# A change to a kernel

A Trainium2 kernel in raw Bass. Each change is traced through the code before it is run; then its result is given, and at the end why.

## The inputs

From the reference program:

~~~python
D_MODEL = 1024
BATCH = 1
SEQ = 128
DEPTH = 1
DEC_BATCH = 1
DEC_SEQ = 512
PAST_LEN = 256
GRID_W = 64
GLA_HEADS = 4
GLA_DK = 64
GLA_DV = 128
GLA_QK = GLA_HEADS * GLA_DK
GLA_V = GLA_HEADS * GLA_DV
GLA_LOWRANK = 16
GLA_GATE_NORM = 16.0
GLA_CHUNK = 64
NA_HEADS = 8
NA_HD = 64
NA_W = NA_HEADS * NA_HD
NA_WIN_ROWS = 8
NA_WIN_COLS = 16
D_FF = 2816
CONV_W = 3
EPS = 1e-6
Q_BLOCK = 128
IN_SIZES = (GLA_QK, GLA_QK, GLA_V, GLA_V, GLA_LOWRANK, GLA_LOWRANK, NA_W, NA_W, NA_W, D_MODEL, D_MODEL)
D_IN = sum(IN_SIZES)
kernel_name = 'hybrid_gla_natten_prefix_dit_step'
_drawn_inputs = setup_inputs
def setup_inputs(seed: int = 0) -> dict:
    key = jax.random.key(seed)
    ks = jax.random.split(key, 28)
    nrm = lambda kk, shape, s=1.0: jax.random.normal(kk, shape, jnp.float32) * s
    gain = lambda kk, shape: 1.0 + 0.02 * jax.random.normal(kk, shape, jnp.float32)
    L = DEPTH
    return {
        'x_prompt': nrm(ks[0], (BATCH, SEQ, D_MODEL)),
        'x_sample': nrm(ks[1], (DEC_BATCH, DEC_SEQ, D_MODEL)),
        'c': nrm(ks[2], (DEC_BATCH, D_MODEL)),
        'cache_na_k': nrm(ks[3], (DEC_BATCH, L, PAST_LEN, NA_HEADS, NA_HD)),
        'cache_na_v': nrm(ks[4], (DEC_BATCH, L, PAST_LEN, NA_HEADS, NA_HD)),
        'state_gla_fwd': nrm(ks[5], (DEC_BATCH, L, GLA_HEADS, GLA_DK, GLA_DV), 2.0),
        'state_gla_bwd': nrm(ks[6], (DEC_BATCH, L, GLA_HEADS, GLA_DK, GLA_DV), 2.0),
        'c_ctx': nrm(ks[7], (D_MODEL,)),
        'w_ada': nrm(ks[8], (L, D_MODEL, 6 * D_MODEL), 0.3 * D_MODEL ** -0.5),
        'b_ada': nrm(ks[9], (L, 6 * D_MODEL), 0.02),
        'g_norm_mix': gain(ks[10], (L, D_MODEL)),
        'w_in': nrm(ks[11], (L, D_MODEL, D_IN), D_MODEL ** -0.5),
        'w_alpha_fwd': nrm(ks[12], (L, GLA_LOWRANK, GLA_QK), GLA_LOWRANK ** -0.5),
        'b_alpha_fwd': nrm(ks[13], (L, GLA_QK), 0.1),
        'w_alpha_bwd': nrm(ks[14], (L, GLA_LOWRANK, GLA_QK), GLA_LOWRANK ** -0.5),
        'b_alpha_bwd': nrm(ks[15], (L, GLA_QK), 0.1),
        'g_gla_norm': gain(ks[16], (L, GLA_DV)),
        'g_q_norm': gain(ks[17], (L, NA_HD)),
        'g_k_norm': gain(ks[18], (L, NA_HD)),
        'rpb': nrm(ks[19], (L, NA_HEADS, 2 * NA_WIN_ROWS - 1, 2 * NA_WIN_COLS - 1), 0.1),
        'w_gla_o': nrm(ks[20], (L, GLA_V, D_MODEL), GLA_V ** -0.5),
        'w_na_o': nrm(ks[21], (L, NA_W, D_MODEL), NA_W ** -0.5),
        'w_out': nrm(ks[22], (L, D_MODEL, D_MODEL), D_MODEL ** -0.5),
        'g_norm_ffn': gain(ks[23], (L, D_MODEL)),
        'w_up': nrm(ks[24], (L, D_MODEL, 2 * D_FF), D_MODEL ** -0.5),
        'w_conv': nrm(ks[25], (L, CONV_W, 2 * D_FF), CONV_W ** -0.5),
        'b_conv': nrm(ks[26], (L, 2 * D_FF), 0.02),
        'w_down': nrm(ks[27], (L, D_FF, D_MODEL), D_FF ** -0.5),
    }
def setup_inputs(seed=0):
    import zlib
    import numpy as np
    out = dict(_drawn_inputs(seed))
    spreads = {}
    factors = {'cache_na_k': 8.0,
     'cache_na_v': 7.984,
     'state_gla_fwd': 8.0,
     'state_gla_bwd': 8.0,
     'g_gla_norm': 37.787,
     'g_q_norm': 8.0,
     'g_k_norm': 8.049,
     'rpb': 8.0,
     'w_na_o': 2.776,
     'g_norm_ffn': 8.0,
     'b_conv': 8.0}
    for name, (base, spread) in spreads.items():
        noise = np.random.default_rng([zlib.crc32(name.encode()), seed]).standard_normal(out[name].shape)
        drawn = base * np.exp(spread * noise) if base else spread * noise
        out[name] = __import__('jax').numpy.asarray(drawn.astype(out[name].dtype))
    for name, factor in factors.items():
        out[name] = (out[name] * factor).astype(out[name].dtype)
    return out
~~~

## The kernel

This version passes the check below. Parts that the changes do not touch are left out, as marked.

~~~python
from contextlib import ExitStack
import concourse.bass as bass
from concourse import mybir
P = 128
F32 = mybir.dt.float32
F32R = mybir.dt.float32r
U8 = mybir.dt.uint8
I32 = mybir.dt.int32
ACT = mybir.ActivationFunctionType
ALU = mybir.AluOpType
AX = mybir.AxisListType
D = 1024
NK = D // P
SAMPLE, CONTEXT = 512, 128
TOK = SAMPLE + CONTEXT
NT = TOK // P
HALF = TOK // 2
BANK = 512
PAST = 256
GH, DK, DV = 4, 64, 128
NH, HD = 8, 64
GRID_W, ROWS = 64, 8
GC = 16
# ... lines 24 to 32 left out
C_NA = C_GLA + 12
C_MG = C_NA + 12
# ... lines 35 to 38 left out
DOWN_K = [8, 7, 7]
ADA_FIRST = 16
ADA_GROUPS = (1024, 0, 1536, 512)
V_W0, V_BADA, V_GMIX, V_GFFN, V_BAF, V_BAB, V_GGLA, V_GQ, V_GK = 0, 44, 92, 100, 108, 110, 112, 113, 114
# ... lines 43 to 50 stand in the diff
                    g_ffn, w_up, w_conv, b_conv, w_down, tables, level_masks,
                    y_prompt, y_sample, new_k, new_v, new_sf, new_sb):
    with ExitStack() as ctx:
        base = 16512
        def at(name, offset, shape, dt=F32):
            return nc.alloc_sbuf_tensor_at(name, [P] + list(shape), dt, offset=base + offset)
        def sem(name):
            return ctx.enter_context(nc.semaphore(name))
        ident = at("ident", 0, [P])
# ... lines 60 to 67 left out
        one = at("one", 3680, [1])
# ... lines 69 to 77 left out
        R = H + 40960
# ... lines 79 to 93 left out
        kc_tok = at("kc_tok", R + 80896, [2, NH * HD])
        window = at("window", R + 0, [896])
        level_mask = at("level_mask", R + 3584, [N_LEVEL, P], U8)
        bias8 = at("bias8", R + 5120, [NH, 384])
        kcT = at("kcT", R + 17408, [4, PAST])
        vc = at("vc", R + 21504, [2, NH * HD])
        nqk = at("nqk", R + 25600, [8, TOK])
        nv_tok = at("nv_tok", R + 46080, [NT, NH * HD])
        v_tok = at("v_tok", R + 56320, [NT, GH * DV])
        lvl = at("lvl", R + 66560, [2, 4, TOK])
# ... lines 104 to 106 left out
        U = at("U", R + 97376, [12, TOK])
        A = at("A", R + 107616, [2, NT, 2, P])
        kt = at("kt", R + 97376, [2, NT, 256])
        S = at("S", R + 87040, [2, 4, 2, DV])
# ... lines 111 to 117 left out
        og_rs = at("og_rs", R + 112736, [2, TOK])
# ... lines 119 to 136 stand in the diff
        mix_lo = at("mix_lo", R + 20480, [NK, TOK], F32R)
# ... lines 138 to 158 left out
        PJ = ctx.enter_context(nc.psum_tensor("PJ", [P, 4 * BANK], F32))
        PA = ctx.enter_context(nc.psum_tensor("PA", [P, 4 * BANK], F32))
        def halves(ps, pair):
            return ps[:, pair * 2 * BANK:(pair + 1) * 2 * BANK].rearrange("p (b n) -> p b n", b=2)[:, :, 0:HALF]
        def by_half(t):
            return t.rearrange("p (b n) -> p b n", b=2)
# ... lines 165 to 168 left out
        past_in, mask_in = sem("past_in"), sem("mask_in")
# ... lines 170 to 179 left out
        kct_ps, kct_cp = sem("kct_ps"), sem("kct_cp")
# ... lines 181 to 184 left out
        tile_ready, tile_freed = sem("tile_ready"), sem("tile_freed")
# ... lines 186 to 189 left out
        lv_arg, lv_exp, lv_set, lv_ps, lv_cp = (sem(n) for n in (
            "lv_arg", "lv_exp", "lv_set", "lv_ps", "lv_cp"))
        kt_ps = sem("kt_ps")
        decay_set, s0_in, kv_ps, s_set, s_copied, s_stored = (sem(n) for n in (
            "decay_set", "s0_in", "kv_ps", "s_set", "s_copied", "s_stored"))
        gr_silu, o_ps, o_cp = sem("gr_silu"), sem("o_ps"), sem("o_cp")
# ... lines 196 to 206 stand in the diff
        ada2_hid, ada2_lod, ada2_used, ada2_rows, ada2_ps, ada2_cp, mod_all = (sem(n) for n in (
# ... lines 208 to 228 left out
        def _(sp):
# ... lines 230 to 260 left out
            with sp.Fori(0, 10) as i:
                chunk(1, 0, w_in_v, i * 256 + IN_NA, i * 2 + C_NA - 1)
                chunk(0, 0, w_in_v, i * 256 + (IN_NA + 128), i * 2 + C_NA)
# ... lines 264 to 270 stand in the diff
            for a in range(4):
                ada_rest_piece(a, ADA_FIRST * P)
            with sp.Fori(0, NK - 1) as j:
                chunk(1, 0, w_in_v, j * 128 + (IN_MNA + P), j * 2 + (C_POST + 1))
                sp.wait_ge(ada2_used, j * 4 + 2)
# ... lines 276 to 301 left out
        def _(pool):
            def lo(slot, ready, k=8):
# ... lines 304 to 315 stand in the diff
                src = rpb[0, :, ROWS - 1 - q:2 * ROWS - 1 - q, :].unsqueeze(0).to_broadcast([GC, NH, ROWS, 31])
                pool.dma_start(rpb_rows[q * GC:(q + 1) * GC, :, :, :], src).then_inc(rpb_in, 16)
                if q % 4 == 3:
                    lo(q // 4, q // 4 + 3)
# ... lines 320 to 341 left out
            for n in range(4):
                if n == 2:
                    pool.wait_ge(nvt_ps, NT)
                for x in range(2):
                    pool.tensor_tensor(qk_rs[n][:, x, :], nqk[:, n + 4 * x, :], nqk[:, n + 4 * x, :], ALU.mult)\
                        .then_inc(sq_set, 1)
# ... lines 348 to 359 stand in the diff
            with pool.Fori(0, NK) as j:
                lo(1, j * 2 + C_POST + 1)
                lo(0, j * 2 + C_POST + 2)
            with pool.Fori(0, 4) as j:
# ... lines 364 to 372 left out
        def _(pe):
            def project(slot, ready, hi, lo, ps, pair, k0=0, k1=8, w0=0, start=True, stop=True, done=None):
                if ready is not None:
                    pe.wait_ge(lo_done, ready)
                for k in range(k0, k1):
                    for b in range(2):
                        out = ps[:, (2 * pair + b) * BANK:(2 * pair + b) * BANK + HALF]
                        tok = slice(b * HALF, (b + 1) * HALF)
                        pe.matmul(out, whi[:, slot, w0 + k, :], hi(k)[:, tok], start=start and k == k0, stop=False)
                        pe.matmul(out, whi[:, slot, w0 + k, :], lo(k)[:, tok], start=False, stop=False)
                    for b in range(2):
                        out = ps[:, (2 * pair + b) * BANK:(2 * pair + b) * BANK + HALF]
                        tok = slice(b * HALF, (b + 1) * HALF)
                        mm = pe.matmul(out, wlo[:, slot, w0 + k, :], hi(k)[:, tok], start=False, stop=stop and k == k1 - 1)
                if done is not None:
                    mm.then_inc(done, 1)
# ... lines 389 to 397 left out
            for t in range(NT):
# ... lines 399 to 401 left out
                for f in range(NK):
# ... lines 403 to 413 stand in the diff
                    pe.wait_ge(rows_set, g - 1)
                pe.wait_ge(ada_in[g], 32)
                for q in range(2):
                    for j in range(4):
                        mm = pe.matmul(PA[32 * j:32 * j + 32, (g % 2) * BANK:(g % 2 + 1) * BANK], cond32[:, 4 * q + j, :],
                                       half[:, g % 2, 4 * q + j, :], start=q == 0, stop=q == 1)
                mm.then_inc(ada_ps, 1)
            def rows_to_columns(g):
# ... lines 422 to 425 left out
                mm.then_inc(mod_ps, 1)
            def modulation(out, w_hi, w_lo, q):
                for k in range(2):
                    pe.matmul(out, cond4[:, 2 * q + k, :], w_hi[:, k, :], start=q == 0 and k == 0, stop=False)
                    mm = pe.matmul(out, cond4[:, 2 * q + k, :], w_lo[:, k, :], start=False, stop=q == 3 and k == 1)
# ... lines 431 to 437 stand in the diff
                modulation_rows(2 * half_ + 1)
# ... lines 439 to 445 left out
                for n in range(2):
                    pe.wait_ge(lo_done, n + 1)
                    for k in range(4 * half_, 4 * half_ + 4):
# ... lines 449 to 455 stand in the diff
                if m >= 2:
                    pe.wait_ge(la_abs, m - 1)
                    pe.wait_ge(la_min, m - 1)
                for b in range(2):
                    mm = pe.matmul(PA[:, (m % 2) * 1024 + b * BANK:(m % 2) * 1024 + b * BANK + HALF],
# ... lines 461 to 469 left out
            def next_bank():
                n = bank_seq[0]
                bank_seq[0] += 1
                if n >= 4:
                    pe.wait_ge(lv_cp, n - 3)
                return (n % 4) * BANK
            def v_rows():
# ... lines 477 to 479 left out
                for t in range(NT):
                    at_ = next_bank()
                    for f in range(4):
                        tr = pe.transpose(PA[:, at_ + f * P:at_ + (f + 1) * P], U[:, 4 + f, t * P:(t + 1) * P], ident[:, :])
                    tr.then_inc(vt_ps, 1)
# ... lines 485 to 499 stand in the diff
                    for t0 in (0, 2, 4):
                        at_ = next_bank()
                        for t in range(t0, min(t0 + 2, NT)):
# ... lines 503 to 520 left out
            for s in range(4):
                for d in range(2):
                    t = NT - 1 if s == 3 else (s if d == 0 else 3 - s)
                    for hd in range(GH):
                        dt, r = hd // 2, hd % 2
                        o = s * BANK + d * 256 + dt * P
                        mm = pe.matmul(PA[64 * r:64 * r + 64, o:o + P],
                                       kt[:, d, t, dt * P + 64 * r:dt * P + 64 * r + 64],
                                       v_tok[:, t, hd * DV:(hd + 1) * DV], start=True, stop=True)
                mm.then_inc(kv_ps, 1)
# ... lines 531 to 554 stand in the diff
                if t == 4:
                    pe.wait_ge(nvt_cp, 1)
                for f in range(4):
                    tr = pe.transpose(PA[:, (t % 4) * BANK + f * P:(t % 4) * BANK + (f + 1) * P],
                                      nvraw[:, f, t * P:(t + 1) * P], ident[:, :])
                tr.then_inc(nvt_ps, 1)
            for n in range(4):
# ... lines 562 to 577 left out
                mm.then_inc(sq_ps, 1)
            pe.wait_ge(og_ln, 4)
            pe.wait_ge(sq_ln, 4)
            for f in range(4):
# ... lines 582 to 650 stand in the diff
            def rest(j, pieces_):
# ... lines 652 to 744 left out
        def _(act):
            def on_constant():
                act.wait_ge(const_set, 4)
            def hi(slot, loaded):
                act.wait_ge(raw_in[slot], loaded * 32)
                act.activation(whi[:, slot, :, :], wraw[:, slot, :, :], ACT.Copy).then_inc(hi_done, 1)
# ... lines 751 to 778 left out
            act.activation(x_rs[:, :], x_rs[:, :], ACT.Exp, scale=-0.5).then_inc(rs_done, 1)
            act.dma_start(window[:, :], tables[:, 384:384 + 896]).then_inc(mask_in, 16)
            act.dma_start(level_mask[:, :, :].bitcast(I32), level_masks).then_inc(mask_in, 16)
            for t in range(3):
# ... lines 783 to 795 stand in the diff
            for m in range(4):
                act.wait_ge(la_ps, m + 1)
                act.activation(by_half(la_e[:, m, :]), halves(PA, m % 2), ACT.Abs,
                               bias=vec[:, 0, V_BAF + m:V_BAF + m + 1]).then_inc(la_abs, 1)
# ... lines 800 to 812 left out
            for a in range(12):
# ... lines 814 to 832 left out
                if a == 9:
                    act.activation(decay[:, :, :], Y[:, :, :, P:P + 1].rearrange("p m t o -> p m (t o)"), ACT.Exp,
                                   scale=1.0 / 16).then_inc(decay_set, 1)
            act.wait_ge(s_copied, 1)
            for d, st in enumerate((new_sf, new_sb)):
# ... lines 838 to 845 stand in the diff
                                   .rearrange("p (t dt n) -> p t dt n", dt=2, n=P), ACT.Copy).then_inc(o_cp, 1)
                    g += 1
            act.wait_ge(o_cp, 6)
# ... lines 849 to 875 left out
            act.dma_start(new_v[0, 0].rearrange("s h d -> s (h d)"), nv_tok[:, NT - 1, :]).then_inc(nv_stored, 16)
            act.wait_ge(og_lod, GH)
            act.wait_ge(ko_ps, 1)
# ... lines 879 to 916 stand in the diff
                act.activation(ada_rest_hi[:, a % 2], ada_rest[:, a], ACT.Copy).then_inc(ada2_hid, 1)
            act.preload_act_table_set("sigmoid_and_others")
            with act.Fori(0, NK) as j:
                on_constant()
                act.wait_ge(gate_cp, NK)
# ... lines 922 to 1003 left out
        def _(dve):
            def bc(ap, shape):
                return ap.to_broadcast(shape)
            def on_constant():
                dve.wait_ge(const_set, 4)
# ... lines 1009 to 1120 left out
            def args(n):
# ... lines 1122 to 1144 left out
                else:
# ... lines 1146 to 1151 left out
                    else:
                        dve.tensor_tensor(q, bc(yb[:, :, P:P + 1], [P, 2 * NT, P]), yb[:, :, 0:P], ALU.subtract)
                        dve.tensor_copy(k, yb[:, :, 0:P]).then_inc(lv_arg, 1)
            def decayed(n):
# ... lines 1156 to 1165 stand in the diff
                            PA[:, bank():bank() + nt * 256].rearrange("p (m n) -> p m n", n=P)))
            dve.tensor_scalar(lvl[:, 0, 0:2, :], U[:, 0:2, :], 2.0, None, ALU.mult)
            dve.tensor_copy(lvl[:, 0, 2:4, :], U[:, 2:4, :]).then_inc(lv_set, 1)
# ... lines 1169 to 1207 left out
            for hd in range(GH):
# ... lines 1209 to 1212 left out
                dve.tensor_tensor(oT[:, hd, :], oT[:, hd, :], U[:, 8 + hd, :], ALU.mult).then_inc(og_g, 1)
                dve.wait_ge(sq_rs, hd + 1)
                for x, g in ((0, V_GQ), (1, V_GK)):
                    dve.scalar_tensor_tensor(out=nqk[:, hd + 4 * x, :], in0=nqk[:, hd + 4 * x, :], scalar=vec[:, 0, g:g + 1],
                                             in1=qk_rs[hd][:, x, :], op0=ALU.mult, op1=ALU.mult).then_inc(nqk_set, 1)
# ... lines 1218 to 1272 stand in the diff
                    dve.tensor_tensor(ada_rest_lo[:, a], ada_rest[:, a], ada_rest_hi[:, a % 2].bitcast(F32), ALU.subtract)\
# ... lines 1274 to 1373 left out
    col = p % GC
    for at_, first, group, offsets in ((384, 1, None, (-1, 0, 1)), (768, 0, 0, (0, 1)), (1024, 3, 3, (-1, 0))):
# ... lines 1376 to 1406 left out
~~~

## The check

Each version is built for the chip and then run in the instruction-level simulator with its race detector on. The run must end, and the outputs must be finite and agree with the reference within bounds. A version can fail by a data race, a semaphore race, a deadlock, NaN or inf, wrong values, a read of memory that it has not written, or a refusal by the build. The simulator fills memory that was never written with NaN and refuses most reads of bytes that still belong to an earlier tile. The race detector takes semaphore waits and drains, with what follows from them, as order. Queue order serves between TensorE's matmuls and transposes, except in the row-tile case below; on another engine it does not order a compute instruction's write after an earlier compute instruction's read, whatever the distance. It also counts as data races, when nothing orders them, two engines on one PSUM bank and 32-partition quadrant, reads included; two matmuls from different row tiles of one tiling mode into one bank and quadrant; and two Pool instructions in which different Q7 cores both read or both write the same 16 partitions, the cores being counted from each operand's start partition. A wait on an engine's compute instruction covers its earlier compute instructions. Most reads of SBUF or PSUM bytes last written under another tensor's name are refused, padding included.

## Change 1, to the kernel above

~~~diff
--- before.py
+++ after.py
@@ -43,8 +43,7 @@
 V_W1, V_W2, V_C, V_CCTX = 0, 44, 88, 96
 ROWS_0, ROWS_1, ROWS_2 = 115, 104, 44
 KEYS = [(0, 2, 384), (0, 3, 0), (1, 3, 0), (2, 2, 640)]
-GATE_K = [(0, 0, 2), (0, 2, 2), (0, 4, 2), (0, 6, 1), (0, 7, 1),
-          (1, 0, 1), (1, 1, 1), (1, 2, 1), (1, 3, 1), (1, 4, 2), (1, 6, 2)]
+GATE_K = [(0, 0, 3), (0, 3, 6), (0, 6, 8), (1, 0, 4), (1, 4, 8)]
 N_LEVEL = 8
 def hybrid_dit_step(nc, x_prompt, x_sample, c, cache_k, cache_v, state_f, state_b, c_ctx, w_ada, b_ada,
                     g_mix, w_in, w_af, b_af, w_ab, b_ab, g_gla, g_q, g_k, rpb, w_gla_o, w_na_o, w_out,
@@ -119,18 +118,19 @@
         og_hi = at("og_hi", R + 66560, [GH, TOK], F32R)
         og_lo = at("og_lo", R + 76800, [GH, TOK], F32R)
         sg = at("sg", R + 107616, [NK, TOK])
-        o_tok = at("o_tok", R + 128096, [NT, NH * HD])
         qk_rs = [at(f"qk_rs{n}", o, [2, TOK]) for n, o in enumerate((R + 56320, R + 61440, R + 128096, R + 133216))]
-        qk_n = at("qk_n", R + 61440, [2, TOK])
-        kc_pair = at("kc_pair", R + 87040, [PAST])
-        k_out = at("k_out", R + 138496, [NH * HD])
-        bias = at("bias", R + 88064, [2, 896])
-        sc = at("sc", R + 95232, [2, TOK])
-        pT = at("pT", R + 100352, [2, TOK])
-        mx = at("mx", R + 105984, [2, 10])
-        nmx = at("nmx", R + 106080, [10])
-        psm = at("psm", R + 106144, [10])
-        rin = at("rin", R + 106208, [10])
+        k_out = at("k_out", R + 104960, [NH * HD])
+        sc = at("sc", R + 56320, [2, 2, TOK])
+        pT = at("pT", R + 128096, [2, TOK])
+        bias = at("bias", R + 133216, [2, 896])
+        ona = at("ona", R + 140384, [TOK])
+        mx_loc = at("mx_loc", R + 142944, [2, 2])
+        mx_ctx = at("mx_ctx", R + 142976, [2, 2])
+        nmx = at("nmx", R + 143008, [2, 2])
+        psm = at("psm", R + 143040, [2, 2])
+        rin = at("rin", R + 143072, [2, 2])
+        rin_wide = at("rin_wide", R + 3584, [2, HD])
+        rin_t = at("rin_t", R + 4096, [P])
         ona_hi = at("ona_hi", R + 87040, [4, TOK], F32R)
         ona_lo = at("ona_lo", R + 97280, [4, TOK], F32R)
         mix_hi = at("mix_hi", R + 0, [NK, TOK], F32R)
@@ -196,11 +196,11 @@
         og_sqd, og_st, og_ln, og_rsd, og_n, og_g, og_hid, og_lod = (sem(n) for n in (
             "og_sqd", "og_st", "og_ln", "og_rsd", "og_n", "og_g", "og_hid", "og_lod"))
         nvt_ps, nvt_cp, nv_stored = sem("nvt_ps"), sem("nvt_cp"), sem("nv_stored")
-        bias_set, sq_set, sq_ps, sq_ln, sq_rs, nqk_set, qk_set, kcp_set, ko_ps, ko_cp, ko_stored = (sem(n) for n in (
-            "bias_set", "sq_set", "sq_ps", "sq_ln", "sq_rs", "nqk_set", "qk_set", "kcp_set", "ko_ps", "ko_cp", "ko_stored"))
-        sc_ps, sc_mx, sc_cp, sc_exp, pt_ps, pt_cp, pv_ps, rin_set, pv_cp, gate_cp = (sem(n) for n in (
-            "sc_ps", "sc_mx", "sc_cp", "sc_exp", "pt_ps", "pt_cp", "pv_ps", "rin_set", "pv_cp", "gate_cp"))
-        on_ps, on_hi, on_lo = sem("on_ps"), sem("on_hi"), sem("on_lo")
+        bias_set, sq_set, sq_ps, sq_ln, sq_rs, nqk_set, ko_ps, ko_cp, ko_stored = (sem(n) for n in (
+            "bias_set", "sq_set", "sq_ps", "sq_ln", "sq_rs", "nqk_set", "ko_ps", "ko_cp", "ko_stored"))
+        sc_ps, sc_mx, sc_cp, sc_exp, pt_ps, pt_cp, pv_ps, rin_set, wide_set, rint_set, pv_cp, gate_cp = (sem(n) for n in (
+            "sc_ps", "sc_mx", "sc_cp", "sc_exp", "pt_ps", "pt_cp", "pv_ps", "rin_set", "wide_set", "rint_set", "pv_cp", "gate_cp"))
+        on_hi, on_lo = sem("on_hi"), sem("on_lo")
         mna_ps, bg_ps, bn_ps, sg_set, sn_set, t1_set, t2_set, mixf_set, mixhi_set, mixlo_set = (sem(n) for n in (
             "mna_ps", "bg_ps", "bn_ps", "sg_set", "sn_set", "t1_set", "t2_set", "mixf_set", "mixhi_set", "mixlo_set"))
         ada2_in = [sem(f"ada2_in{i}") for i in range(4)]
@@ -264,7 +264,7 @@
             chunk(1, 0, w_in_v, IN_MNA, C_POST - 1)
             chunk(0, 0, w_go_v, 0, C_POST, src2=w_no_v)
             sp.wait_ge(nvt_cp, NT)
-            sp.wait_ge(pv_cp, 40)
+            sp.wait_ge(pv_cp, 20)
             sp.wait_ge(nv_stored, 16)
             def ada_rest_piece(a, at_):
                 sp.dma_start(ada_rest[:, a, :, :], ada_piece(at_, a)).then_inc(ada2_in[a], 16)
@@ -304,12 +304,12 @@
                 pool.wait_ge(hi_done, ready)
                 pool.tensor_tensor(wlo[:, slot, 0:k, :], wraw[:, slot, 0:k, :],
                                    whi[:, slot, 0:k, :].bitcast(F32), ALU.subtract).then_inc(lo_done, 1)
+            lo(0, 1)
             pool.dma_start(kc_tok[:, :, :], cache_k[0, 0].rearrange("(b p) h d -> p b (h d)", p=P)).then_inc(past_in, 16)
             pool.dma_start(vc[:, :, :], cache_v[0, 0].rearrange("(b p) h d -> p b (h d)", p=P)).then_inc(past_in, 16)
             pool.wait_ge(const_set, 4)
             pool.dma_start(w_alpha[0:16, 0:256], w_af[0]).then_inc(past_in, 16)
             pool.dma_start(w_alpha[16:32, 256:512], w_ab[0]).then_inc(past_in, 16)
-            lo(0, 1)
             lo(1, 2)
             pool.wait_ge(hlo_set, NK)
             for q in range(ROWS):
@@ -348,12 +348,13 @@
             pool.wait_ge(bias8_set, 1)
             pool.wait_ge(mask_in, 32)
             pool.wait_ge(o_ps, 6)
-            with pool.Fori(0, 4) as j:
-                pool.wait_ge(sc_cp, j * 10)
-                b8 = bias8[:, bass.ds(j * 2, 2), :]
+            pool.wait_ge(nqk_set, 8)
+            for j in range(4):
+                if j:
+                    pool.wait_ge(sc_mx, 10 * j - 2)
                 for lo_at, n, src in ((0, 384, 0), (384, 256, 128), (640, 256, 0)):
                     mk = window[:, lo_at:lo_at + n].unsqueeze(1).to_broadcast([P, 2, n])
-                    pool.tensor_tensor(bias[:, :, lo_at:lo_at + n], b8[:, :, src:src + n], mk, ALU.add)\
+                    pool.tensor_tensor(bias[:, :, lo_at:lo_at + n], bias8[:, 2 * j:2 * j + 2, src:src + n], mk, ALU.add)\
                         .then_inc(bias_set, 1)
                 lo(1, j * 2 + C_MG + 1)
                 lo(0, j * 2 + C_MG + 2)
@@ -403,11 +404,6 @@
                     tr = pe.transpose(PJ[:, (t % 2) * 1024 + f * P:(t % 2) * 1024 + (f + 1) * P],
                                       x_rows[:, t, f * P:(f + 1) * P], ident[:, :])
                 tr.then_inc(xt_ps, 1)
-            pe.wait_ge(past_in, 64)
-            for j in range(4):
-                for b in range(2):
-                    tr = pe.transpose(PA[:, j * PAST + b * P:j * PAST + (b + 1) * P], kc_tok[:, b, j * P:(j + 1) * P], ident[:, :])
-            tr.then_inc(kct_ps, 1)
             def modulation_rows(g):
                 half = ada_lo_half if g < 2 else ada_hi_half
                 if g >= 2:
@@ -431,7 +427,6 @@
                 return mm
             pe.wait_ge(cond_done, 4)
             pe.wait_ge(const_set, 6)
-            pe.wait_ge(kct_cp, 1)
             pe.wait_ge(vec_done, 1)
             for half_ in range(2):
                 modulation_rows(2 * half_)
@@ -449,7 +444,13 @@
                         pe.wait_ge(hlo_set, k + 1)
                         project(n, None, hh, hl, PJ, n, k0=k, k1=k + 1, start=k == 0, stop=k == NK - 1,
                                 done=tile_ready if k == NK - 1 else None)
+            pe.wait_ge(past_in, 64)
+            for j in range(4):
+                for b in range(2):
+                    tr = pe.transpose(PA[:, j * PAST + b * P:j * PAST + (b + 1) * P], kc_tok[:, b, j * P:(j + 1) * P], ident[:, :])
+            tr.then_inc(kct_ps, 1)
             pe.wait_ge(tile_freed, 1)
+            pe.wait_ge(kct_cp, 1)
             pe.wait_ge(mod_set, 4)
             pe.wait_ge(ones_in, 32)
             for m in range(4):
@@ -485,15 +486,17 @@
             def level(n):
                 w = n % 2
                 pe.wait_ge(lv_set, n + 1)
-                for r in range(2):
-                    for t0 in (0, 2, 4):
-                        at_ = next_bank()
-                        for t in range(t0, min(t0 + 2, NT)):
-                            for dt in range(2):
-                                o = at_ + ((t - t0) * 2 + dt) * P
+                for t0 in (0, 2, 4):
+                    at_ = (next_bank(), next_bank())
+                    nt = min(2, NT - t0)
+                    for t in range(t0, t0 + nt):
+                        for dt in range(2):
+                            for r in range(2):
+                                o = at_[r] + ((t - t0) * 2 + dt) * P
                                 mm = pe.matmul(PA[:, o:o + P], lvl[64 * r:64 * r + 64, w, 2 + dt, t * P:(t + 1) * P],
                                                lvl[64 * r:64 * r + 64, w, dt, t * P:(t + 1) * P], start=True, stop=True)
-                        mm.then_inc(lv_ps, 1)
+                                if t == t0 + nt - 1 and dt == 1:
+                                    mm.then_inc(lv_ps, 1)
             def key_rows():
                 for d in range(2):
                     pe.wait_ge(lv_set, N_LEVEL + d + 1)
@@ -531,24 +534,27 @@
             attention_tile(11)
             pe.wait_ge(s_set, 12)
             pe.wait_ge(s_copied, 1)
-            g = 0
-            for r in range(2):
-                for t0 in (0, 2, 4):
-                    if g >= 4:
-                        pe.wait_ge(o_cp, g - 3)
-                    for t in range(t0, min(t0 + 2, NT)):
-                        for dt in range(2):
+            for g, t0 in enumerate((0, 2, 4)):
+                nt = min(2, NT - t0)
+                if g == 2:
+                    pe.wait_ge(o_cp, 2)
+                for t in range(t0, t0 + nt):
+                    for dt in range(2):
+                        for r in range(2):
                             hd = 2 * dt + r
-                            o = (g % 4) * BANK + ((t - t0) * 2 + dt) * P
+                            o = ((2 * g + r) % 4) * BANK + ((t - t0) * 2 + dt) * P
                             mm = pe.matmul(PA[:, o:o + P], v_tok[:, t, hd * DV:(hd + 1) * DV], A[:, r, t, dt, :],
                                            start=True, stop=t == NT - 1)
-                            if t < NT - 1:
-                                for d in range(2):
-                                    mm = pe.matmul(PA[:, o:o + P], S[64 * r:64 * r + 64, d, t, dt, :],
-                                                   lvl[64 * r:64 * r + 64, d, dt, t * P:(t + 1) * P],
-                                                   start=False, stop=d == 1)
-                    mm.then_inc(o_ps, 1)
-                    g += 1
+                            if t == NT - 1 and dt == 1:
+                                mm.then_inc(o_ps, 1)
+                        for d in range(2 if t < NT - 1 else 0):
+                            for r in range(2):
+                                o = ((2 * g + r) % 4) * BANK + ((t - t0) * 2 + dt) * P
+                                mm = pe.matmul(PA[:, o:o + P], S[64 * r:64 * r + 64, d, t, dt, :],
+                                               lvl[64 * r:64 * r + 64, d, dt, t * P:(t + 1) * P],
+                                               start=False, stop=d == 1)
+                                if t == t0 + nt - 1 and dt == 1 and d == 1:
+                                    mm.then_inc(o_ps, 1)
             pe.wait_ge(tile_freed, C_NA + 12)
             for t in range(NT):
                 pe.wait_ge(o_cp, (5, 6, 6, 6, 6)[t])
@@ -582,69 +588,73 @@
                 pe.wait_ge(nqk_set, 2 * f + 2)
                 tr = pe.transpose(PA[:, 1024 + f * P:1024 + (f + 1) * P], nqk[:, 4 + f, SAMPLE:TOK], ident[:, :])
             tr.then_inc(ko_ps, 1)
-            with pe.Fori(0, 4) as j:
-                pe.wait_ge(qk_set, j + 1)
-                for m in range(11):
-                    if m < 10:
-                        r, i = m // 5, m % 5
+            def scores(s):
+                j, i = s // 5, s % 5
+                t0, nt = KEYS[i][:2] if i < 4 else (4, 1)
+                if s == 0:
+                    pe.wait_ge(nqk_set, 8)
+                    pe.wait_ge(ko_cp, 1)
+                else:
+                    pe.wait_ge(sc_mx, 2 * s)
+                near = [(0, b) for b in range(nt)]
+                past = [(1, b) for b in range(2)] if i < 4 else []
+                for first, second in zip(near + past, past + near):
+                    for r, (kind, b) in ((0, first), (1, second)):
                         hs = slice(64 * r, 64 * r + 64)
-                        pe.wait_ge(sc_cp, j * 10 + m)
-                        q = qk_n[hs, 0, i * P:(i + 1) * P]
-                        if i < 4:
-                            t0, nt, _ = KEYS[i]
-                            pe.matmul(PA[:, 0:nt * P], q, qk_n[hs, 1, t0 * P:(t0 + nt) * P], start=True, stop=True)
-                            pe.wait_ge(pv_cp, j * 10 + max(m - 2, 0))
-                            if m == 0:
-                                pe.wait_ge(kcp_set, j + 1)
-                            pe.matmul(PA[:, BANK:BANK + PAST], q, kc_pair[hs, :], start=True, stop=True).then_inc(sc_ps, 1)
+                        q = nqk[hs, j, i * P:(i + 1) * P]
+                        if kind == 0:
+                            mm = pe.matmul(PA[:, r * BANK + b * P:r * BANK + (b + 1) * P], q,
+                                           nqk[hs, 4 + j, (t0 + b) * P:(t0 + b + 1) * P], start=True, stop=True)
                         else:
-                            pe.matmul(PA[:, 0:P], q, qk_n[hs, 1, SAMPLE:TOK], start=True, stop=True).then_inc(sc_ps, 1)
-                    if m >= 1:
-                        i = (m - 1) % 5
-                        nb = KEYS[i][1] + 2 if i < 4 else 1
-                        pe.wait_ge(sc_exp, j * 10 + m)
-                        if m >= 2:
-                            pe.wait_ge(pt_cp, j * 10 + (m - 1))
-                        else:
-                            pe.wait_ge(ko_cp, 1)
-                        for b in range(nb):
-                            tr = pe.transpose(PA[:, 1024 + b * P:1024 + (b + 1) * P],
-                                              sc[:, (m - 1) % 2, b * P:(b + 1) * P], ident[:, :])
-                        tr.then_inc(pt_ps, 1)
-                    b, k, nk = GATE_K[m]
-                    if m == 5:
-                        pe.wait_ge(gate_cp, j * 2)
-                    if m == 9:
-                        pe.wait_ge(gate_cp, j * 2 + 1)
-                    project((b + 1) % 2, j * 2 + (C_MG + b + 1) if k == 0 else None, hh, hl, PJ, (b + 1) % 2,
-                            k0=k, k1=k + nk, start=k == 0, stop=k + nk == 8, done=tile_ready if k + nk == 8 else None)
-                    if m >= 1:
-                        r, i = (m - 1) // 5, (m - 1) % 5
-                        pe.wait_ge(pt_cp, j * 10 + m)
-                        if m >= 2:
-                            pe.wait_ge(pv_cp, j * 10 + (m - 1))
-                        else:
-                            pe.wait_ge(sc_cp, j * 10 + (m + 1))
-                        o = BANK + 256 + 64 * ((m - 1) % 2)
-                        col = j * 128 + r * 64
-                        if i < 4:
-                            t0, nt, _ = KEYS[i]
-                            vs = [nv_tok[:, t0 + b, bass.ds(col, HD)] for b in range(nt)] + \
-                                 [vc[:, b, bass.ds(col, HD)] for b in range(2)]
-                        else:
-                            vs = [nv_tok[:, 4, bass.ds(col, HD)]]
-                        for b, v in enumerate(vs):
-                            mm = pe.matmul(PA[:, o:o + HD], pT[:, (m - 1) % 2, b * P:(b + 1) * P], v,
-                                           start=b == 0, stop=b == len(vs) - 1)
-                        mm.then_inc(pv_ps, 1)
-            pe.wait_ge(pv_cp, 40)
-            for f in range(4):
-                if f >= 2:
-                    pe.wait_ge(on_lo, f - 1)
-                for t in range(NT):
-                    tr = pe.transpose(PA[:, (f % 2) * 1024 + t * P:(f % 2) * 1024 + (t + 1) * P],
-                                      o_tok[:, t, f * P:(f + 1) * P], ident[:, :])
-                tr.then_inc(on_ps, 1)
+                            o = 2 * BANK + r * PAST + b * P
+                            mm = pe.matmul(PA[:, o:o + P], q, kcT[hs, j, b * P:(b + 1) * P], start=True, stop=True)
+                mm.then_inc(sc_ps, 1)
+            def probabilities(s):
+                i = s % 5
+                nb = KEYS[i][1] + 2 if i < 4 else 1
+                pe.wait_ge(sc_exp, 2 * s + 2)
+                if s:
+                    pe.wait_ge(pt_cp, s)
+                    pe.wait_ge(pv_cp, s)
+                for r in range(2):
+                    for b in range(nb):
+                        out = PJ[:, (2 + r) * BANK + b * P:(2 + r) * BANK + (b + 1) * P] if b < 4 else \
+                            PA[:, 3 * BANK + 256 + r * P:3 * BANK + 256 + (r + 1) * P]
+                        tr = pe.transpose(out, sc[:, s % 2, r, b * P:(b + 1) * P], ident[:, :])
+                tr.then_inc(pt_ps, 1)
+            def values(s):
+                j, i = s // 5, s % 5
+                pe.wait_ge(pt_cp, s + 1)
+                pe.wait_ge(wide_set, s + 1)
+                pe.transpose(PA[:, 3 * BANK + P:3 * BANK + 2 * P], rin_wide[:, :, :].rearrange("p r n -> p (r n)"), ident[:, :])
+                col = [(2 * j + r) * HD for r in range(2)]
+                if i < 4:
+                    t0, nt, _ = KEYS[i]
+                    vs = [(nv_tok, t0 + b) for b in range(nt)] + [(vc, b) for b in range(2)]
+                else:
+                    vs = [(nv_tok, 4)]
+                for b, (v, t) in enumerate(vs):
+                    for r in range(2):
+                        mm = pe.matmul(PA[64 * r:64 * r + 64, 3 * BANK:3 * BANK + P], v[:, t, col[r]:col[r] + HD],
+                                       pT[:, r, b * P:(b + 1) * P], start=b == 0, stop=b == len(vs) - 1)
+                mm.then_inc(pv_ps, 1)
+            def gate_part(s):
+                j, i = s // 5, s % 5
+                b, k0, k1 = GATE_K[i]
+                n = 2 * j + b
+                if k0 == 0 and n:
+                    pe.wait_ge(gate_cp, n)
+                project((b + 1) % 2, C_MG + n + 1 if k0 == 0 else None, hh, hl, PJ, 0, k0=k0, k1=k1,
+                        start=k0 == 0, stop=k1 == 8, done=tile_ready if k1 == 8 else None)
+            for s in range(21):
+                if s < 20:
+                    scores(s)
+                if s:
+                    probabilities(s - 1)
+                if s < 20:
+                    gate_part(s)
+                if s:
+                    values(s - 1)
             pe.wait_ge(on_lo, 4)
             pe.wait_ge(og_lod, 4)
             pe.wait_ge(gate_cp, NK)
@@ -783,13 +793,13 @@
                 act.wait_ge(xt_ps, t + 1)
                 act.activation(xT[:, :, t * P:(t + 1) * P], PJ[:, (t % 2) * 1024:(t % 2 + 1) * 1024]
                                .rearrange("p (f n) -> p f n", n=P), ACT.Copy).then_inc(xt_cp_act, 1)
-            act.wait_ge(kct_ps, 1)
-            act.activation(kcT[:, :, :].rearrange("p a b -> p (a b)"), PA[:, 0:1024], ACT.Copy).then_inc(kct_cp, 1)
             hi(0, 1)
             hi(1, 1)
             for k in range(NK):
                 act.wait_ge(ht_set, k + 1)
                 act.activation(h_hi[:, k, :], h_t[:, k % 2, :], ACT.Copy).then_inc(hhi_set, 1)
+            act.wait_ge(kct_ps, 1)
+            act.activation(kcT[:, :, :].rearrange("p a b -> p (a b)"), PA[:, 0:1024], ACT.Copy).then_inc(kct_cp, 1)
             act.wait_ge(tile_ready, 1)
             hi(0, 2)
             act.activation(by_half(z[0:32, :]), halves(PJ, 0)[0:32], ACT.Copy).then_inc(tile_freed, 1)
@@ -838,8 +848,8 @@
                 act.dma_start(st[0, 0].rearrange("(t r) d v -> (r d) t v", r=2), s_out[:, d, :, :]).then_inc(s_stored, 16)
             g = 0
             o_v = oT[:, :, :].rearrange("p (dt r) (t n) -> p r t dt n", r=2, n=P)
-            for r in range(2):
-                for t0 in (0, 2, 4):
+            for t0 in (0, 2, 4):
+                for r in range(2):
                     nt = min(2, NT - t0)
                     act.wait_ge(o_ps, g + 1)
                     act.activation(o_v[:, r, t0:t0 + nt], PA[:, (g % 4) * BANK:(g % 4) * BANK + nt * 256]
@@ -879,38 +889,36 @@
             act.activation(k_out[:, :], PA[:, 1024:1024 + NH * HD], ACT.Copy).then_inc(ko_cp, 1)
             act.wait_ge(ko_cp, 1)
             act.dma_start(new_k[0, 0].rearrange("s h d -> s (h d)"), k_out[:, :]).then_inc(ko_stored, 16)
-            act.activation(kc_pair[:, :], kcT[:, 0, :], ACT.Copy).then_inc(kcp_set, 1)
-            with act.Fori(0, 4) as j:
-                on_constant()
-                for m in range(11):
-                    if m >= 1:
-                        i = (m - 1) % 5
-                        n = (KEYS[i][1] + 2) * P if i < 4 else P
-                        act.wait_ge(pt_ps, j * 10 + m)
-                        if m >= 3:
-                            act.wait_ge(pv_ps, j * 10 + (m - 2))
-                        act.activation(pT[:, (m - 1) % 2, 0:n], PA[:, 1024:1024 + n], ACT.Copy).then_inc(pt_cp, 1)
-                    if m == 10:
-                        act.activation(kc_pair[:, :].unsqueeze(1), kcT[:, bass.ds((j + 1) % 4, 1), :], ACT.Copy).then_inc(kcp_set, 1)
-                    if m < 10:
-                        i = m % 5
-                        n = (KEYS[i][1] + 2) * P if i < 4 else P
-                        act.wait_ge(sc_cp, j * 10 + (m + 1))
-                        act.activation(sc[:, m % 2, 0:n], sc[:, m % 2, 0:n], ACT.Exp, bias=nmx[:, m:m + 1],
-                                       accum_out=psm[:, m:m + 1]).then_inc(sc_exp, 1)
-                    if m in (5, 10):
-                        b = m // 5 - 1
-                        act.wait_ge(tile_ready, j * 2 + (C_MG + b + 1))
-                        hi((b + 1) % 2, j + (14 + b))
-                        act.activation(by_half(sg[:, bass.ds(j * 2 + b, 1), :].rearrange("p a n -> p (a n)")),
-                                       halves(PJ, (b + 1) % 2), ACT.Copy).then_inc(gate_cp, 1)
-            act.wait_ge(kcp_set, 5)
-            for f in range(4):
-                act.wait_ge(on_ps, f + 1)
-                ps = PA[:, (f % 2) * 1024:(f % 2) * 1024 + TOK]
-                act.activation(ona_hi[:, f, 0:SAMPLE].rearrange("p (r g c) -> p r g c", g=4, c=GC),
-                               ps[:, 0:SAMPLE].rearrange("p (g r c) -> p r g c", g=4, c=GC), ACT.Copy)
-                act.activation(ona_hi[:, f, SAMPLE:TOK], ps[:, SAMPLE:TOK], ACT.Copy).then_inc(on_hi, 1)
+            on_constant()
+            for s in range(22):
+                i = s % 5
+                if 1 <= s <= 20:
+                    nb = KEYS[(s - 1) % 5][1] + 2 if (s - 1) % 5 < 4 else 1
+                    act.wait_ge(pt_ps, s)
+                    n = min(nb, 4) * P
+                    cp = act.activation(pT[:, :, 0:n], PJ[:, 2 * BANK:4 * BANK].rearrange("p (r n) -> p r n", r=2)[:, :, 0:n], ACT.Copy)
+                    if nb == 5:
+                        cp = act.activation(pT[:, :, 4 * P:5 * P],
+                                            PA[:, 3 * BANK + 256:4 * BANK].rearrange("p (r n) -> p r n", r=2), ACT.Copy)
+                    cp.then_inc(pt_cp, 1)
+                if s < 20:
+                    n = (KEYS[i][1] + 2) * P if i < 4 else P
+                    for r in range(2):
+                        act.wait_ge(sc_cp, 2 * s + r + 1)
+                        act.activation(sc[:, s % 2, r, 0:n], sc[:, s % 2, r, 0:n], ACT.Exp, bias=nmx[:, s % 2, r:r + 1],
+                                       accum_out=psm[:, s % 2, r:r + 1]).then_inc(sc_exp, 1)
+                    if i in (2, 4):
+                        b = GATE_K[i][0]
+                        n = s // 5 * 2 + b
+                        act.wait_ge(tile_ready, C_MG + n + 1)
+                        act.activation(by_half(sg[:, n, :]), halves(PJ, 0), ACT.Copy).then_inc(gate_cp, 1)
+                        hi((b + 1) % 2, n // 2 + 14 + b)
+                if 1 <= s <= 20:
+                    act.wait_ge(pv_ps, s)
+                    act.activation(rin_t[:, :], PA[:, 3 * BANK + P:3 * BANK + 2 * P], ACT.Copy).then_inc(rint_set, 1)
+                if s >= 6 and i == 1:
+                    act.wait_ge(pv_cp, s - 1)
+                    act.activation(ona_hi[:, s // 5 - 1, :], ona[:, :], ACT.Copy).then_inc(on_hi, 1)
             def rest_hi(j, a):
                 act.wait_ge(ada2_in[a], j * 16 + 16)
                 act.wait_ge(ada2_used, j * 4 + max(a - 1, 0))
@@ -1156,10 +1164,10 @@
                 dve.wait_ge(lv_exp, n)
                 dve.tensor_tensor(lvl[:, n % 2, :, :], lvl[:, n % 2, :, :], U[:, 0:4, :], ALU.mult).then_inc(lv_set, 1)
             def score_copy(n):
-                for r in range(2):
-                    for g, t0 in enumerate((0, 2, 4)):
+                for g, t0 in enumerate((0, 2, 4)):
+                    for r in range(2):
                         nt = min(2, NT - t0)
-                        dve.wait_ge(lv_ps, 6 * n + 3 * r + g + 1)
+                        dve.wait_ge(lv_ps, 6 * n + 2 * g + r + 1)
                         copied(dve.copy_predicated(
                             A[:, r, t0:t0 + nt, :, :].rearrange("p t d n -> p (t d) n"),
                             bc(level_mask[:, n, :].unsqueeze(1), [P, 2 * nt, P]),
@@ -1218,55 +1226,57 @@
                 if hd >= 1:
                     gla_low(hd - 1)
             gla_low(GH - 1)
-            dve.wait_ge(nqk_set, 8)
-            for x in range(2):
-                cp = dve.tensor_copy(qk_n[:, x, :], nqk[:, 4 * x, :])
-            cp.then_inc(qk_set, 1)
-            with dve.Fori(0, 4) as j:
-                dve.wait_ge(bias_set, j * 3 + 3)
-                for m in range(12):
-                    if m == 10:
-                        for x in range(2):
-                            cp = dve.tensor_copy(qk_n[:, x:x + 1, :], nqk[:, bass.ds((j + 1) % 4 + 4 * x, 1), :])
-                        cp.then_inc(qk_set, 1)
-                    if m < 10:
-                        r, i = m // 5, m % 5
-                        dve.wait_ge(sc_ps, j * 10 + (m + 1))
-                        if m >= 2:
-                            dve.wait_ge(pt_ps, j * 10 + (m - 1))
+            def pair_low(j):
+                dve.wait_ge(on_hi, j + 1)
+                if j == 3:
+                    dve.wait_ge(ko_stored, 16)
+                dve.tensor_tensor(ona_lo[:, j, :], ona[:, :], ona_hi[:, j, :].bitcast(F32), ALU.subtract).then_inc(on_lo, 1)
+            def normalised(s):
+                i = s % 5
+                dve.wait_ge(pv_ps, s + 1)
+                dve.wait_ge(rint_set, s + 1)
+                if s == 0:
+                    dve.wait_ge(s_stored, 32)
+                out = ona[:, 0:SAMPLE].rearrange("p (r g c) -> p g r c", g=4, c=GC)[:, i] if i < 4 else ona[:, SAMPLE:TOK]
+                o, w = PA[:, 3 * BANK:3 * BANK + P], rin_t[:, :]
+                if i < 4:
+                    o, w = (x.rearrange("p (r c) -> p r c", c=GC) for x in (o, w))
+                dve.tensor_tensor(out, o, w, ALU.mult).then_inc(pv_cp, 1)
+            for s in range(22):
+                i = s % 5
+                if s >= 7 and i == 2:
+                    pair_low(s // 5 - 1)
+                if s >= 2:
+                    normalised(s - 2)
+                if s < 20:
+                    dve.wait_ge(sc_ps, s + 1)
+                    if s >= 2:
+                        dve.wait_ge(pt_ps, s - 1)
+                    if i == 0:
+                        dve.wait_ge(bias_set, 3 * (s // 5) + 3)
+                    for r in range(2):
+                        m = slice(r, r + 1)
                         if i < 4:
                             n = KEYS[i][1] * P
                             b0 = KEYS[i][2]
-                            dve.tensor_scalar(sc[:, m % 2, n:n + PAST], PA[:, BANK:BANK + PAST], HD ** -0.5, None, ALU.mult,
-                                              ALU.max, accum_out=mx[:, 1, m:m + 1])
-                            dve.tensor_tensor_reduce(sc[:, m % 2, 0:n], PA[:, 0:n], bias[:, r, b0:b0 + n], HD ** -0.5, -3e38,
-                                                     ALU.add, ALU.max, mx[:, 0, m:m + 1]).then_inc(sc_mx, 1)
-                            dve.wait_ge(sc_mx, j * 10 + (m + 1))
-                            dve.tensor_scalar(nmx[:, m:m + 1], mx[:, 0, m:m + 1], mx[:, 1, m:m + 1], -1.0, ALU.max, ALU.mult)\
+                            dve.tensor_scalar(sc[:, s % 2, r, n:n + PAST], PA[:, 2 * BANK + r * PAST:2 * BANK + (r + 1) * PAST],
+                                              HD ** -0.5, None, ALU.mult, ALU.max, accum_out=mx_ctx[:, s % 2, m])
+                            dve.tensor_tensor_reduce(sc[:, s % 2, r, 0:n], PA[:, r * BANK:r * BANK + n], bias[:, r, b0:b0 + n],
+                                                     HD ** -0.5, -3e38, ALU.add, ALU.max, mx_loc[:, s % 2, m]).then_inc(sc_mx, 1)
+                            dve.wait_ge(sc_mx, 2 * s + r + 1)
+                            dve.tensor_scalar(nmx[:, s % 2, m], mx_loc[:, s % 2, m], mx_ctx[:, s % 2, m], -1.0, ALU.max, ALU.mult)\
                                .then_inc(sc_cp, 1)
                         else:
-                            dve.tensor_scalar(sc[:, m % 2, 0:P], PA[:, 0:P], HD ** -0.5, None, ALU.mult,
-                                              ALU.max, accum_out=mx[:, 1, m:m + 1]).then_inc(sc_mx, 1)
-                            dve.wait_ge(sc_mx, j * 10 + (m + 1))
-                            dve.tensor_scalar(nmx[:, m:m + 1], mx[:, 1, m:m + 1], -1.0, None, ALU.mult).then_inc(sc_cp, 1)
-                    if m >= 2:
-                        q = m - 2
-                        r, i = q // 5, q % 5
-                        dve.wait_ge(pv_ps, j * 10 + (q + 1))
-                        dve.reciprocal(rin[:, q:q + 1], psm[:, q:q + 1]).then_inc(rin_set, 1)
-                        dve.wait_ge(rin_set, j * 10 + (q + 1))
-                        o = BANK + 256 + 64 * (q % 2)
-                        dve.tensor_scalar(o_tok[:, i, bass.ds(j * P + r * HD, HD)], PA[:, o:o + HD], rin[:, q:q + 1], None,
-                                          ALU.mult).then_inc(pv_cp, 1)
-            for f in range(4):
-                dve.wait_ge(on_hi, f + 1)
-                ps = PA[:, (f % 2) * 1024:(f % 2) * 1024 + TOK]
-                dve.tensor_tensor(ona_lo[:, f, 0:SAMPLE].rearrange("p (r g c) -> p r g c", g=4, c=GC),
-                                  ps[:, 0:SAMPLE].rearrange("p (g r c) -> p r g c", g=4, c=GC),
-                                  ona_hi[:, f, 0:SAMPLE].bitcast(F32).rearrange("p (r g c) -> p r g c", g=4, c=GC), ALU.subtract)
-                dve.tensor_tensor(ona_lo[:, f, SAMPLE:TOK], ps[:, SAMPLE:TOK], ona_hi[:, f, SAMPLE:TOK].bitcast(F32),
-                                  ALU.subtract).then_inc(on_lo, 1)
-            dve.wait_ge(qk_set, 5)
+                            dve.tensor_scalar(sc[:, s % 2, r, 0:P], PA[:, r * BANK:r * BANK + P], HD ** -0.5, None, ALU.mult,
+                                              ALU.max, accum_out=mx_ctx[:, s % 2, m]).then_inc(sc_mx, 1)
+                            dve.wait_ge(sc_mx, 2 * s + r + 1)
+                            dve.tensor_scalar(nmx[:, s % 2, m], mx_ctx[:, s % 2, m], -1.0, None, ALU.mult).then_inc(sc_cp, 1)
+                if 1 <= s <= 20:
+                    dve.wait_ge(sc_exp, 2 * s)
+                    dve.reciprocal(rin[:, (s - 1) % 2, :], psm[:, (s - 1) % 2, :]).then_inc(rin_set, 1)
+                    dve.wait_ge(rin_set, s)
+                    dve.tensor_copy(rin_wide[:, :, :], bc(rin[:, (s - 1) % 2, :].unsqueeze(2), [P, 2, HD])).then_inc(wide_set, 1)
+            pair_low(3)
             with dve.Fori(0, NK) as j:
                 for a in range(4):
                     dve.wait_ge(ada2_hid, j * 4 + (a + 1))
~~~

### Trace

1. The diff, in its order:
 - `GATE_K` goes from 11 pieces to 5.
 - SBUF names: `o_tok`, `qk_n` and `kc_pair` go. `sc`, `pT`, `bias`, `ona`, `rin_wide`, `rin_t` and the small statistics are placed anew, and `k_out` moves.
 - Semaphores: `qk_set`, `kcp_set` and `on_ps` go; `wide_set` and `rint_set` come.
 - SP waits `pv_cp` 20 instead of 40.
 - Pool: `lo(0, 1)` moves before the cache DMAs; the bias loop is unrolled and waits on `sc_mx`.
 - PE: the `kcT` transposes move after the first projections; `level` and the GLA output loops put r innermost; attention becomes `scores`, `probabilities`, `values`, `gate_part` on both heads of a pair.
 - ACT and DVE: matching rewrites of the copies, exponentials, reciprocals and normalisation.

2. `level`. Does r innermost put both row tiles in one bank? `at_ = (next_bank(), next_bank())` and `o = at_[r] + ...` give r = 0 and r = 1 separate banks. In level 0, t0 = 0 takes banks 1, 2; t0 = 2 takes 3, 0; t0 = 4 takes 1, 2 after `lv_cp` 6 and 7. Increments come in order 2g + r, and DVE waits `6 * n + 2 * g + r + 1`. The last trip is 6n + 6. This is consistent, and reuse by the other row tile is ordered through `lv_cp`.

3. GLA output. Banks are (2g + r) % 4: g = 0 uses 0, 1; g = 1 uses 2, 3; g = 2 uses 0, 1 after `o_cp` 2. For t0 = 4 the only tile is t = 4, so `o_ps` rises in the first r loop, twice; for the others it rises at d = 1. The total is 6. Does interleaving spoil accumulation? In one bank each (t, dt) group does start, d = 0, d = 1 before the next start there, so no open group is cleared. ACT's order (t0, then r) matches. The later waits `(5, 6, 6, 6, 6)` cover banks 0 and 1, last read by copies 5 and 6.

4. `kcT` move. Its transposes write PA banks 0 and 1, and ACT copies them after the eight `h_hi` copies; PE waits `kct_cp` 1 before the la matmuls. Whether the preceding modulation readers of those banks are done by then depends partly on left-out lines.

5. SBUF. `sc` is 2·2·640·4 = 10240 bytes, R+56320 to 66560, below `og_hi`. `pT` ends at 133216, `bias` at 140384, `ona` at 142944. Pool writes `bias` after `nqk_set` 8, when the `qk_rs` readers are done. `k_out` (104960 to 107008) overlaps `ona_lo` slice 3, which starts at 97280 + 7680 = 104960; `pair_low(3)` waits `ko_stored` 16. `rin_wide` and `rin_t` lie over the level masks, whose reads are long past by the attention chain.

6. Bias reuse. For j = 1, Pool waits `sc_mx` 8: the near reads of s = 0..3 give two each, and s = 4 uses no bias. For j = 3 it waits 28, through s = 13. The counts fit.

7. `scores`, the banks. Near blocks go to `PA[:, r * BANK + b * P:...]`: bank 0 for r = 0, bank 1 for r = 1. Past blocks go to `o = 2 * BANK + r * PAST + b * P`: bank 2 for both heads, r = 0 in columns 0–255 and r = 1 in columns 256–511. Operands are `hs = slice(64 * r, 64 * r + 64)`, so r selects row tiles at 0 and 64 of the 64-row mode. Outputs span all 128 partitions, hence all four quadrants.

8. Trip s = 0 by hand: i = 0, `KEYS[0]` gives nt = 2. `near + past` is n0, n1, p0, p1; `past + near` is p0, p1, n0, n1. Issue order is:
 r0 n0 (bank 0), r1 p0 (bank 2); r0 n1 (bank 0), r1 p1 (bank 2); r0 p0 (bank 2), r1 n0 (bank 1); r0 p1 (bank 2), r1 n1 (bank 1).
 Each pair uses different banks. Across pairs, however, r1 p1 into bank 2 is followed immediately by r0 p0 into bank 2.

9. Does anything order those two? The function waits at its head only (`nqk_set`, `ko_cp`), and `.then_inc(sc_ps, 1)` follows the last matmul. No wait lies between r1 p1 and r0 p0. The Trainium skill's page "PSUM — Partial Sum Buffer" says different row tiles may not access one PSUM bank at the same time and that software must synchronise them; it reports collision even for two row tiles in one bank × quadrant. Disjoint columns do not help, since the rule goes by bank and quadrant. The skill also describes matmuls completing in program order, but the check withholds queue order across row tiles.

10. Middle trip, s = 1 (nt = 3): pairs (n0, p0), (n1, p1), (n2, n0), (p0, n1), (p1, n2). r1 p1 into bank 2 and r0 p0 into bank 2 are now two matmuls apart, still without a wait. Last trip, s = 19 (i = 4): only n0 in banks 0 and 1, which is clean. Between trips, `sc_mx` 2s orders bank reuse. The removed code had one head per step, with `sc_cp` waits before the next head reused a bank.

11. Remaining attention. `probabilities` uses PJ banks 2, 3 and PA bank 3 after `pv_cp` s. `values` uses full 128-row contractions, with r choosing column quadrants, so its two starts clear different quadrants. ACT's `rin_t` copy precedes DVE's bank 3 read through `rint_set`. `gate_part` stays in PJ pair 0 with `gate_cp` n. At s = 3 it needs `gate_cp` 1, which ACT gives at s = 2 after `tile_ready`; no cycle appears.

12. Weighing. The fault met first is in `scores` at s = 0: row tile 64 writes bank 2, then row tile 0 writes the same bank and quadrants with nothing between them. It is in the instruction stream on every schedule and recurs in 16 of 20 trips. The other rewritten places close, apart from the hidden lines near the `kcT` move. The forecast is a data race in PSUM bank 2.

Verdict before the run: it fails with a data race (chance of passing: 17 in 100).

### Result

The version failed with a data race.

~~~text
PsumBankConflict: PSUM bank conflict (core 0): PE WRITE(PA) and the earlier PE WRITE(PA) both use PSUM bank 6, partitions 0-31, and nothing orders them: the earlier instruction is PE instruction #1643 and engine PE is only synchronized with PE instructions through #1639. PSUM collision: two Tensor Engine matmuls from different row tiles (stationary operands at SBUF partitions 64 and 0, tiling mode 64x128) write the same PSUM bank quadrant (partitions 0-127 and 0-127) without ordering. The PE array runs different row tiles of one tiling mode concurrently; on trn2 this is NRT error 1004 (PSUM_COLLISION) at 4 or more fp32 columns per matmul and silently wrong sums at 1-2 columns.
Prior Instruction I-2182 :  PE Matmult out=[dt.float32@PA_set+1408:[[2048, 128], [1, 128]]] in=[dt.float32@kcT_83_set+65664:[[1024, 64], [1, 128]], dt.float32@nqk_85_set+327680:[[5120, 64], [1, 128]]] start_tensor_calc=True stop_tensor_calc=True tile_size=(64, 128) tile_position=(64, 0) 
Current Instruction I-2183 :  PE Matmult out=[dt.float32@PA_set+1024:[[2048, 128], [1, 128]]] in=[dt.float32@kcT_83_set:[[1024, 64], [1, 128]], dt.float32@nqk_85_set:[[5120, 64], [1, 128]]] start_tensor_calc=True stop_tensor_calc=True tile_size=(64, 128) tile_position=(0, 0) 
~~~

## Trying a fix

Steps 8 and 9 found it: I-2182 is r1 p1 (PA+1408), I-2183 r0 p0 (PA+1024), both bank 6, PA's third. A repair can order them: a counted wait or an explicit drain. Likewise `pair_low` reads `ona` unfenced before `normalised` rewrites it.

~~~diff
--- before.py
+++ after.py
@@ -201,5 +201,5 @@
         sc_ps, sc_mx, sc_cp, sc_exp, pt_ps, pt_cp, pv_ps, rin_set, wide_set, rint_set, pv_cp, gate_cp = (sem(n) for n in (
             "sc_ps", "sc_mx", "sc_cp", "sc_exp", "pt_ps", "pt_cp", "pv_ps", "rin_set", "wide_set", "rint_set", "pv_cp", "gate_cp"))
-        on_hi, on_lo = sem("on_hi"), sem("on_lo")
+        on_hi, on_lo, sc_past = sem("on_hi"), sem("on_lo"), sem("sc_past")
         mna_ps, bg_ps, bn_ps, sg_set, sn_set, t1_set, t2_set, mixf_set, mixhi_set, mixlo_set = (sem(n) for n in (
             "mna_ps", "bg_ps", "bn_ps", "sg_set", "sn_set", "t1_set", "t2_set", "mixf_set", "mixhi_set", "mixlo_set"))
@@ -607,6 +607,10 @@
                                            nqk[hs, 4 + j, (t0 + b) * P:(t0 + b + 1) * P], start=True, stop=True)
                         else:
+                            if r == 0 and b == 0:
+                                pe.wait_ge(sc_past, 4 * j + i + 1)
                             o = 2 * BANK + r * PAST + b * P
                             mm = pe.matmul(PA[:, o:o + P], q, kcT[hs, j, b * P:(b + 1) * P], start=True, stop=True)
+                            if r == 1 and b == 1:
+                                mm.then_inc(sc_past, 1)
                 mm.then_inc(sc_ps, 1)
             def probabilities(s):
@@ -1236,4 +1240,6 @@
                 dve.wait_ge(pv_ps, s + 1)
                 dve.wait_ge(rint_set, s + 1)
+                if s and i == 0:
+                    dve.wait_ge(on_lo, s // 5)
                 if s == 0:
                     dve.wait_ge(s_stored, 32)
~~~

With nt at least 2, both r1 past blocks precede r0 p0, so `sc_past` reaches 4j + i + 1 before its wait and cannot deadlock. `on_lo` likewise comes from the `pair_low` just issued. Three semaphores went and three now come. The remaining risk is a fault hidden until now: the new SBUF places and the `pv_cp` 20 wait rest partly on left-out lines. A pass is likelier than not. Chance of passing: 73 in 100.

The patched version passed the check.

The run confirms that with both new waits the version meets the check; it was not run on a chip. `sc_past` cures the collision, and both heads of a pair stay interleaved. PE now holds r0 p0 until r1 p1 has completed. The `on_lo` wait orders the `ona` rewrite; no run tested it alone.

## Why change 1 failed

The deciding rule is in the check, the message and the PSUM page: matmuls of different row tiles of one tiling mode into one bank and quadrant need synchronisation, disjoint columns or not. Before the change, one head ran per step, and `sc_cp` waits stood before the next head reused a bank. A chip would likely be harmed: the message gives error 1004 at four or more columns, and these write 128 (not run).

The trace in hindsight. The cause was reached rightly. Steps 8 and 9 decided it, with the exact pair, s = 0 and bank. Step 12 is false in "The other rewritten places close": `pair_low(0)`, at s = 7, reads `ona[:, :]`, and `normalised(5)` in the same trip then writes its first block; `pv_ps` and `rint_set` come from other engines and nothing waits on `on_lo` there. By the check's rule DVE queue order does not order that write after the read. No run reported it; the patched version adds that wait too, `dve.wait_ge(on_lo, s // 5)`. Step 11 never traced `ona`. Step 4, and the bank numbers in step 2 (`v_rows` also calls `next_bank`), rested on left-out lines; the run went past those matmuls, and past steps 2 and 3, without a report.

To carry over. When matmuls from different row tiles of one tiling mode are interleaved, list the bank and quadrants of each in issue order. Wherever one row tile enters a bank and quadrant that another row tile wrote earlier, at any distance and even at other columns, look for a wait or drain that orders the two.
